# A change to a kernel

A Trainium2 kernel in raw Bass. Each change is traced through the code before it is run; then its result is given, and at the end why.

## The inputs

From the reference program:

~~~python
D_MODEL = 1024
BATCH = 1
SEQ = 1024
DEPTH = 2
GRID_W = 64
CTX_LEN = 256
N_GROUPS = 4
GROUP_W = D_MODEL // N_GROUPS
MIX_W = N_GROUPS * GROUP_W
N_H = 4
HEAD_DIM = GROUP_W // N_H
ROT_DIM = HEAD_DIM // 2
ROPE_THETA = 10000.0
Q_BLOCK = 128
DIFF_QK = HEAD_DIM // 2
MLA_Q_RANK = D_MODEL // 4
MLA_KV_RANK = D_MODEL // 8
MLA_NOPE = HEAD_DIM
MLA_ROPE = ROT_DIM
GLA_DK = HEAD_DIM // 2
GLA_GATE_RANK = 16
GLA_GATE_NORM = 16.0
RET_DK = HEAD_DIM // 2
CHUNK = 64
FFN_HIDDEN = -(-8 * D_MODEL // (3 * 256)) * 256
RMS_EPS = 1e-6
IN_SIZES = (
    N_H * 2 * DIFF_QK, N_H * 2 * DIFF_QK, N_H * HEAD_DIM,
    MLA_Q_RANK, MLA_KV_RANK, MLA_ROPE,
    N_H * GLA_DK, N_H * GLA_DK, N_H * HEAD_DIM, N_H * HEAD_DIM,
    GLA_GATE_RANK, GLA_GATE_RANK,
    N_H * RET_DK, N_H * RET_DK, N_H * HEAD_DIM, N_H * HEAD_DIM,
)
IN_WIDTH = sum(IN_SIZES)
IN_SPLITS = tuple(int(s) for s in np.cumsum(IN_SIZES)[:-1])
kernel_name = 'hybrid_parallel_group_dit_trunk'
def setup_inputs(seed: int = 0) -> dict:
    key = jax.random.key(seed)
    ks = jax.random.split(key, 22)
    def nrm(k, shape, s):
        return jax.random.normal(k, shape, jnp.float32) * s
    eps = 2.0 ** (-5.0 - np.arange(N_H))
    ret_logit = jnp.asarray(np.log((1.0 - eps) / eps).astype(np.float32))
    return {
        'x': nrm(ks[0], (BATCH, SEQ, D_MODEL), 1.0),
        'c': nrm(ks[1], (BATCH, D_MODEL), 1.0),
        'ctx': nrm(ks[2], (BATCH, CTX_LEN, D_MODEL), 1.0),
        'c_ctx': nrm(ks[3], (D_MODEL,), 1.0),
        'ada_w': nrm(ks[4], (DEPTH, D_MODEL, 6 * D_MODEL), 0.5 * D_MODEL ** -0.5),
        'ada_b': nrm(ks[5], (DEPTH, 6 * D_MODEL), 0.02),
        'norm_g': 1.0 + nrm(ks[6], (DEPTH, 4, D_MODEL), 0.02),
        'w_in': nrm(ks[7], (DEPTH, D_MODEL, IN_WIDTH), D_MODEL ** -0.5),
        'diff_lam': nrm(ks[8], (DEPTH, 4, DIFF_QK), 0.1),
        'diff_norm': 1.0 + nrm(ks[9], (DEPTH, HEAD_DIM), 0.02),
        'mla_q_norm': 1.0 + nrm(ks[10], (DEPTH, MLA_Q_RANK), 0.02),
        'mla_kv_norm': 1.0 + nrm(ks[11], (DEPTH, MLA_KV_RANK), 0.02),
        'mla_w_uq': nrm(ks[12], (DEPTH, MLA_Q_RANK, N_H * (MLA_NOPE + MLA_ROPE)), MLA_Q_RANK ** -0.5),
        'mla_w_ukv': nrm(ks[13], (DEPTH, MLA_KV_RANK, N_H * (MLA_NOPE + HEAD_DIM)), MLA_KV_RANK ** -0.5),
        'gla_w_gate': nrm(ks[14], (DEPTH, 2, GLA_GATE_RANK, N_H * GLA_DK), GLA_GATE_RANK ** -0.5),
        'gla_b_gate': nrm(ks[15], (DEPTH, 2, N_H * GLA_DK), 0.1),
        'gla_norm': 1.0 + nrm(ks[16], (DEPTH, HEAD_DIM), 0.02),
        'ret_decay': ret_logit + nrm(ks[17], (DEPTH, 2, N_H), 0.01),
        'ret_norm': 1.0 + nrm(ks[18], (DEPTH, HEAD_DIM), 0.02),
        'w_out': nrm(ks[19], (DEPTH, MIX_W, D_MODEL), MIX_W ** -0.5),
        'ffn_w_in': nrm(ks[20], (DEPTH, D_MODEL, 2 * FFN_HIDDEN), D_MODEL ** -0.5),
        'ffn_w_out': nrm(ks[21], (DEPTH, FFN_HIDDEN, D_MODEL), FFN_HIDDEN ** -0.5),
    }
def setup_inputs(seed=0):
    import zlib
    import numpy as np
    out = dict(_drawn_inputs(seed))
    spreads = {}
    factors = {'diff_lam': 5.914,
     'diff_norm': 8.0,
     'mla_q_norm': 8.0,
     'mla_kv_norm': 8.0,
     'gla_b_gate': 5.286,
     'gla_norm': 8.0,
     'ret_norm': 8.0}
    for name, (base, spread) in spreads.items():
        noise = np.random.default_rng([zlib.crc32(name.encode()), seed]).standard_normal(out[name].shape)
        drawn = base * np.exp(spread * noise) if base else spread * noise
        out[name] = jnp.asarray(drawn.astype(out[name].dtype))
    for name, factor in factors.items():
        out[name] = (out[name] * factor).astype(out[name].dtype)
    return out
~~~

## The kernel

This version passes the check below. Parts that the changes do not touch are left out, as marked.

~~~python
from contextlib import ExitStack
import concourse.bass as bass
from concourse import mybir
F32 = mybir.dt.float32
F32R = mybir.dt.float32r
ALU = mybir.AluOpType
ACT = mybir.ActivationFunctionType
AX = mybir.AxisListType
P = 128
BANK = 512
D = 1024
KD = D // P
CTX, LAT = 256, 1024
N = CTX + LAT
NT = N // P
CT = CTX // P
DEPTH = 2
NH = 4
HD = 64
DK = 32
# ... lines 21 to 26 left out
HID = 2816
KH = HID // P
EPS = 1e-6
GATE_NORM = 16.0
# ... lines 31 to 34 left out
IN_W = 0
# ... lines 36 to 38 left out
IN_CHUNKS = 8
IN_C = IN_W // IN_CHUNKS
ADA_FIRST = 2 * KD
# ... lines 42 to 46 left out
R_H = 0
R_A = KD * N
# ... lines 49 to 54 left out
R_GZ = R_VD + NT * 256
R_B = R_GZ + 2 * N
ARENA = 50048
H_LO, H_HI = R_H, R_A
MIX_LO, MIX_HI = R_H, ARENA - KD * N
FFN_T = BANK
# ... lines 61 to 67 left out
def build(nc, t):
    ctx = ExitStack()
    with ctx:
        def sb(name, shape):
            return ctx.enter_context(nc.sbuf_tensor(name, shape, F32))
        made = {}
        def sem(name):
            if name not in made:
                made[name] = ctx.enter_context(nc.semaphore(name))
            return made[name]
# ... lines 78 to 80 left out
        xdram = nc.dram_tensor("xdram", [P, KD, N], F32).ap()
# ... lines 82 to 84 left out
        def region(start, *dims, parts=P, dtype=F32):
            size = 1
            for d in dims:
                size *= d
            assert start + size <= ARENA
            key = (start, size, dtype is F32R)
            if key not in placed:
                name = f"{'part' if dtype is F32R else 'region'}_{start}_{size}"
                placed[key] = nc.alloc_sbuf_tensor_at(name, [P, size], dtype, offset=arena_at + 4 * start)
            a = placed[key][0:parts, :]
            if len(dims) == 2:
                a = a.rearrange("p (a b) -> p a b", a=dims[0])
            if len(dims) == 3:
                a = a.rearrange("p (a b c) -> p a b c", a=dims[0], b=dims[1])
            if len(dims) == 4:
                a = a.rearrange("p (a b c d) -> p a b c d", a=dims[0], b=dims[1], c=dims[2])
            return a
        def region_r(start, *dims):
            return region(start, *dims, dtype=F32R)
        psum = ctx.enter_context(nc.psum_tensor("psum", [P, 8 * BANK], F32))
        def bank(b, n=BANK, parts=P):
            return psum[0:parts, b * BANK:b * BANK + n]
        ident = sb("ident", [P, P])
        ones = sb("ones", [P, P])
        eps = sb("eps", [P, 1])
# ... lines 110 to 121 left out
        mods_v = mods[:].rearrange("p (l w k s) -> p l w k s", l=DEPTH, w=6, k=KD)
# ... lines 123 to 145 left out
        def handover(who, eng):
            turn[who] += 1
            eng.drain().then_inc(sem("stage_done"), 1)
            eng.wait_ge(sem("stage_done"), 5 * turn[who])
        def first_token(layer, last_part):
# ... lines 151 to 183 stand in the diff
            mixers = l + (j > 0)
# ... lines 185 to 197 stand in the diff
        _at = [R_H + 2 * IN_W]
        def take(*dims, parts=P):
            size = 1
            for d in dims:
                size *= d
# ... lines 203 to 214 left out
        T_SS, T_SR, T_RS, T_RT = (take(NT, 2) for _ in range(4))
# ... lines 216 to 247 left out
        ST_R = take(NT, 2, HD)
        edge = take(2 * P)
        assert _at[0] <= ARENA
        ST_G = region(R_GZ, NC, 2, HD)
# ... lines 252 to 254 left out
        A_PM = [take(N) for _ in range(2)]
        A_PD = [take(N) for _ in range(2)]
        A_PW = take(N)
# ... lines 258 to 278 left out
        def att_tiles(count, eng, slot):
            def tile(i, first):
                for m in range(SLOTS):
                    def half(j):
# ... lines 283 to 304 left out
        class Att:
            def __init__(self, first, count, base, nk, steps):
                self.first, self.count, self.base, self.nk = first, count, base, nk
                self.pieces = att_pieces(nk)
                self.per = sum(p is not None for p in self.pieces)
                self.steps = steps
# ... lines 311 to 316 left out
            def bank(self, q, p):
                return TURNED + (self.per * q + p) % 2
            def has(self, at):
                return at is not None and self.pieces[at[2]] is not None
        def att_loops(l):
# ... lines 322 to 326 left out
            out.append(Att(CT, NT - CT, NT if l else CT, NT, steps))
            return out
        _at[0] = R_A
        F_HM = [take(D) for _ in range(NT)]
# ... lines 331 to 337 stand in the diff
        PREP_CHUNKS = NT // 2
        FIN_CHUNKS = (7, 3)
        prep_chunk = [ADA_FIRST // ADA_M, ADA_FIRST // ADA_M + PREP_CHUNKS + FIN_CHUNKS[0]]
# ... lines 341 to 357 left out
        FREE = {
            "pe": dict(in_made1=10, yb_made=2, gate_made=1,
                       up_made=1),
            "act": dict(in_kept0=2, yb_kept=2,
                        silu_done=1, proj_out=16),
# ... lines 363 to 368 left out
        block = ctx.enter_context(nc.Block())
        @block.sync
        def _(sp):
# ... lines 372 to 383 left out
            def first_modulation():
                for c in range(ADA_FIRST // ADA_M):
                    sp.dma_start(region(R_H + c * ADA_M * D, ADA_M * D), t["ada_w"][c]).then_inc(sem(f"ada0_in{c}"), 16)
                handover("sp", sp)
            def small(l):
                for dst, src in ((wuq, t["w_uq"][l]), (wukv, t["w_ukv"][l]), (bgate[:], t["b_gate"][l]),
# ... lines 390 to 392 left out
                    sp.dma_start(dst, src).then_inc(sem("small_in"), 16)
                sp.wait_ge(sem("wgate_zero"), l + 1)
                for d in range(2):
                    sp.dma_start(wgate[d * GR:(d + 1) * GR, d, :], t["w_gate"][l, :, d, :]).then_inc(sem("small_in"), 16)
            def load_win(l, u, s):
# ... lines 398 to 419 stand in the diff
                    sp.wait_ge(sem("half_made"), l * NT + n - SLOTS_IN + 1)
                src = t["ada_w"][prep_chunk[l] + n // 2].rearrange("p (k n) -> p k n", k=KD)
                sp.dma_start(P_ADA[n % SLOTS_IN], src[:, :, n % 2 * ADA_HALF:(n % 2 + 1) * ADA_HALF]
# ... lines 423 to 492 left out
            def finish(l):
                sp.dma_start(F_OUTG, t["out_g"][l].partition_broadcast(P)).then_inc(sem("outg_in"), 16)
                first, second = fin_batches(l)
                def load_tile(i):
# ... lines 497 to 500 left out
                    for dst, src in ((F_HM[i][:, 0:512], rows(att)), (F_HM[i][:, 512:1024], rows(scans)),
                                     (F_G[i][:, 0:256], rows(proj)[:, COL["gr"]:COL["gr"] + 256]),
                                     (F_G[i][:, 256:512], rows(proj)[:, COL["rg"]:COL["rg"] + 256])):
                        sp.dma_start(dst, src).then_inc(sem(f"fin_in{i % len(first)}"), 16)
# ... lines 505 to 517 left out
                handover("sp", sp)
            def project_back(l, block=None):
# ... lines 520 to 531 stand in the diff
            def hidden(l, block):
                with sp.Fori(0, KH) as u:
                    for half in range(2):
                        sp.wait_ge(sem(f"wf_ready{half}"), block[0] * KH + u + 1)
                        sp.dma_start(region(WF[half][0], KD * P), t["ffn_in"][l, u, half]
                                     ).then_inc(sem(f"wf_in{half}"), 16)
                handover("sp", sp)
# ... lines 539 to 554 left out
        def _(pe):
            mm = nc.tensor.matmul
            def mm3(out, a, b, start, stop):
                mm(out, a[0], b[0], start=start, stop=False)
                mm(out, a[0], b[1], start=False, stop=False)
                return mm(out, a[1], b[0], start=False, stop=stop)
# ... lines 561 to 570 left out
            def modulation_turn(out, rows, n_m):
                for m in range(n_m):
# ... lines 573 to 578 stand in the diff
                    modulation_rows(bank(c), region(R_H + c * ADA_M * D, KD, BANK)).then_inc(sem("ada0_made"), 1)
                pe.wait_ge(sem("ada0_kept"), ADA_FIRST // ADA_M)
# ... lines 581 to 602 stand in the diff
                with pe.Fori(0, IN_CHUNKS // 2) as u:
                    for s in range(2):
                        w = [region_r(at + s * KD * IN_C, KD, IN_C) for at in (WIN_HI, WIN_LO)]
# ... lines 606 to 853 left out
            def project_back(l, block=None):
                per, kk, src_at, _, w_at, units, chunks, t0, n = back(l, block)
                src = [region_r(at, KD if per == 1 else KH, N if per == 1 else FFN_T) for at in src_at]
                pieces = spans(t0) if per == 1 else [(0, n)]
                first = t0 if per == 1 else 0
                _, hi, lo = unit_slots(w_at, block, kk * P)
                with pe.Fori(0, KD // 2) as u:
                    for s in range(2):
                        for j in range(per):
                            slot = j if per == 2 else s
                            w = [region_r(at, kk, P) for at in (hi[slot], lo[slot])]
                            pe.wait_ge(sem("wb_ready"), units + per * (2 * u + s) + j + 3)
                            if j == 0:
                                pe.wait_ge(sem("yb_kept"), chunks + 2 * u + s + 1)
                            for a, m in pieces:
                                out = psum[:, 3 * s * BANK + a - first:3 * s * BANK + a - first + m]
                                for k in range(kk):
                                    last = mm3(out, [x[:, k, :] for x in w], [x[:, j * kk + k, a:a + m] for x in src],
                                               start=(j == 0 and k == 0), stop=(j == per - 1 and k == kk - 1))
                            last.then_inc(sem("yb_made"), 1)
                handover("pe", pe)
# ... lines 875 to 889 stand in the diff
            for l in range(DEPTH):
                project(l)
# ... lines 892 to 903 left out
        def _(act):
            activation = nc.scalar.activation
            free("act", act)
            act.wait_ge(sem("const_in"), 16 * 7)
# ... lines 908 to 950 stand in the diff
                    act.wait_ge(sem(f"win_in{s}"), 16 * (l * (IN_CHUNKS // 2) + c + 1))
                    nc.scalar.copy(region_r(WIN_HI + s * KD * IN_C, KD * IN_C), region(WIN_LO + s * KD * IN_C, KD * IN_C)
                                   ).then_inc(sem("win_hi"), 1)
                def chunk(u, s, is_last):
# ... lines 955 to 965 left out
                    act.dma_start(proj.rearrange("(t p) (c w) -> p t c w", p=P, w=IN_C)[:, :, 2 * u + s, :],
                                  region(WIN_OUT, NT, IN_C)).then_inc(sem("proj_out"), 16)
# ... lines 968 to 975 left out
            def prepare(l):
# ... lines 977 to 1005 left out
                def keep_products(i):
# ... lines 1007 to 1014 left out
                    root = T_RS[:, i, 1:2]
# ... lines 1016 to 1146 left out
            def attend(l):
                for a in att_loops(l):
# ... lines 1149 to 1159 left out
                    def keep_turned(i, q, p):
# ... lines 1161 to 1164 left out
                        first, end = a.pieces[p]
# ... lines 1166 to 1183 left out
            def finish(l):
                first, second = fin_batches(l)
                def square(i):
                    act.wait_ge(sem(f"fin_in{i % len(first)}"), 64 * (2 * l + i // len(first) + 1))
                    if i >= 2:
                        act.wait_ge(sem("fin_ss"), fin_base[l] + i - 1)
                    activation(F_SQ[i % 2], F_HM[i], ACT.Square).then_inc(sem("fin_sq"), 1)
                def roots(b):
                    i, end = b[0], b[-1] + 1
# ... lines 1193 to 1195 left out
                def gate(i):
# ... lines 1197 to 1226 left out
            def project_back(l, block=None):
                per, kk, _, dst_at, w_at, units, chunks, t0, n = back(l, block)
                raw, hi, _ = unit_slots(w_at, block, kk * P)
                def chunk(c, s, is_first):
                    for j in range(per):
# ... lines 1232 to 1235 left out
                        nc.scalar.copy(region_r(hi[slot], kk * P), region(raw[slot], kk * P)
                                       ).then_inc(sem("wb_hi"), 1)
                    if not is_first:
                        keep(c - 1, 1 - s)
# ... lines 1240 to 1246 stand in the diff
                for s in range(2):
                    chunk(s, s, s == 0)
                with act.Fori(1, KD // 2) as u:
# ... lines 1250 to 1253 left out
            def hidden(l, block):
                index, t0, n = block
                def part(u, half):
                    act.wait_ge(sem(f"wf_in{half}"), 16 * (index * KH + u + 1))
                    act.wait_ge(sem("up_made" if half else "gate_made"), index * KH + u + 1)
                    nc.scalar.copy(region_r(WF[half][1], KD * P), region(WF[half][0], KD * P)
                                   ).then_inc(sem(f"wf_hi{half}"), 1)
                def gate(u):
                    act.wait_ge(sem("gate_made"), index * KH + u + 2)
                    act.wait_ge(sem("up_done"), index * KH + u + 1)
                    activation(region(SILU_AT, n), bank(0, n), ACT.Silu).then_inc(sem("silu_done"), 1)
                def product_part(u):
                    act.wait_ge(sem("up_done"), index * KH + u + 2)
                    nc.scalar.copy(region_r(ACT_HI, KH, FFN_T)[:, u, 0:n], region(ACT_LO, KH, FFN_T)[:, u, 0:n]
                                   ).then_inc(sem("act_hi"), 1)
# ... lines 1269 to 1281 stand in the diff
            for l in range(DEPTH):
                project(l)
# ... lines 1284 to 1295 left out
        def _(dve):
# ... lines 1297 to 1333 left out
            def first_modulation():
# ... lines 1335 to 1342 left out
                keep_modulation(bank(4, 2 * ADA_FIRST), 0, ADA_FIRST)
                dve.drain()
                with_gain(0, 1, 0)
# ... lines 1346 to 1389 stand in the diff
                def part(c, s):
                    dve.wait_ge(sem("win_hi"), l * IN_CHUNKS + c + 1)
                    lo = WIN_LO + s * KD * IN_C
                    rest(region_r(lo, KD * IN_C), region(lo, KD * IN_C), region_r(WIN_HI + s * KD * IN_C, KD * IN_C)
# ... lines 1394 to 1422 left out
            def rotate(out, x, scratch, tok, nh, root=None):
                xc, xs = scratch
                half = DK // 2
# ... lines 1426 to 1636 left out
            def attend(l):
                for a in att_loops(l):
# ... lines 1639 to 1643 left out
                    def join_maps(i, h):
# ... lines 1645 to 1651 left out
                        first, other = A_PD[h % 2][:, 0:a.nk * P], A_PW[:, 0:a.nk * P]
# ... lines 1653 to 1676 left out
            def finish(l):
# ... lines 1678 to 1690 left out
                def scale(i):
# ... lines 1692 to 1712 left out
                first, second = fin_batches(l)
# ... lines 1714 to 1728 left out
                for ll, row, gain in (((0, 2, 1), (0, 4, 2), (0, 5, 3), (1, 1, 0)), ((1, 2, 1), (1, 4, 2), (1, 5, 3)))[l]:
                    with_gain(ll, row, gain)
                handover("dve", dve)
# ... lines 1732 to 1738 stand in the diff
                        dve.wait_ge(sem("wb_hi"), units + per * c + j + 1)
                        rest(region_r(lo[slot], kk * P), region(raw[slot], kk * P), region_r(hi[slot], kk * P)
                             ).then_inc(sem("wb_ready"), 1)
                def add(c):
                    dve.wait_ge(sem("sq_made"), chunks + c + 1)
                    v.tensor_tensor(total, total, new, ALU.add).then_inc(sem("sq_added"), 1)
# ... lines 1745 to 1747 left out
                v.tensor_copy(total, new).then_inc(sem("sq_added"), 1)
# ... lines 1749 to 1754 left out
            def hidden(l, block):
                index, t0, n = block
                def part(u, half):
                    dve.wait_ge(sem(f"wf_hi{half}"), index * KH + u + 1)
                    raw, hi, lo = WF[half]
                    rest(region_r(lo, KD * P), region(raw, KD * P), region_r(hi, KD * P)
                         ).then_inc(sem(f"wf_ready{half}"), 1)
                def product(u):
                    dve.wait_ge(sem("up_made"), index * KH + u + 2)
                    dve.wait_ge(sem("silu_done"), index * KH + u + 2)
                    x = region(ACT_LO, KH, FFN_T)[:, u, 0:n]
                    v.tensor_tensor(x, region(SILU_AT, n), bank(1, n), ALU.mult).then_inc(sem("up_done"), 1)
                    dve.wait_ge(sem("act_hi"), index * KH + u + 1)
# ... lines 1768 to 1778 stand in the diff
            for l in range(DEPTH):
                project(l)
# ... lines 1781 to 1792 left out
        def _(pool):
            def idle():
                handover("pool", pool)
# ... lines 1796 to 1845 left out
            def stage_queries(tok, c):
                for part, at in enumerate((Q_HI, Q_HI, R_QKD)):
                    for j in range(NH):
                        src = region_r(at, 2, NT, P)[j * DK:(j + 1) * DK, c, tok, :]
# ... lines 1850 to 1893 left out
            def prepare(l):
                def rotate(out, x, scratch, tok, nh):
                    xc, xs = scratch
                    half = DK // 2
# ... lines 1898 to 1902 left out
                for i in range(NT):
# ... lines 1904 to 1910 left out
                    rotate(T_RR, x[:, COL["rq"]:COL["rq"] + 8 * DK].rearrange("p (h d) -> p h d", h=8), T_S[2], i, 8)
# ... lines 1912 to 1919 stand in the diff
                prepare(l)
                scan(l)
# ... lines 1922 to 1929 stand in the diff
    tok = np.arange(LAT)
# ... lines 1931 to 1935 left out
    cos[CTX:] = np.tile(np.cos(ang), (1, 2))
    sin[CTX:] = np.tile(np.sin(ang), (1, 2))
# ... lines 1938 to 1946 left out
    at = np.arange(CH, dtype=np.float32)
# ... lines 1948 to 1997 left out
~~~

## The check

Each version is built for the chip and then run in the instruction-level simulator with its race detector on. The run must end, and the outputs must be finite and agree with the reference within bounds. A version can fail by a data race, a semaphore race, a deadlock, NaN or inf, wrong values, a read of memory that it has not written, or a refusal by the build. The simulator fills memory that was never written with NaN and refuses most reads of bytes that still belong to an earlier tile.

## Change 1, to the kernel above

~~~diff
--- before.py
+++ after.py
@@ -151,33 +151,74 @@
             return CTX if last_part and layer == DEPTH - 1 else 0
         def spans(c0):
             return [(c, min(BANK, N - c)) for c in range(c0, N, BANK)]
-        def streams(c0):
-            return ([(1, 0, CTX)] if c0 == 0 else []) + [(0, CTX, N)]
+        def streams(a, b):
+            return [(st, max(a, lo), min(b, hi)) for st, lo, hi in ((1, 0, CTX), (0, CTX, N)) if max(a, lo) < min(b, hi)]
         Y1 = R_A + KD * N
         X_AT = R_A + 2 * KD * N
-        NORMS = [dict(y=None, pre=0, layer=0, c0=0)]
-        for _l in range(DEPTH):
-            NORMS.append(dict(y=Y1, gate=2, gain=1, pre=3, layer=_l, c0=first_token(_l, True)))
-            NORMS.append(dict(y=R_H, gate=5, gain=3, pre=0 if _l < DEPTH - 1 else None, layer=_l,
-                              c0=first_token(_l, True)))
-        for _n in NORMS:
-            _n["pre_layer"] = _n["layer"] + (_n.get("gate") == 5)
-        sq_count, read_count, rs_count = [], [], []
-        _a = _b = _c = 0
-        for _n in NORMS:
-            sq_count.append(_a)
-            read_count.append(_b)
-            rs_count.append(_c)
-            _a += KD * (_n["pre"] is not None)
-            _b += KD * (_n["pre"] is not None) + (_n["y"] is not None)
-            _c += (_n["y"] is not None) + (_n["pre"] is not None)
-        SQ_SUM, SQ_NEW = H_HI, H_HI + N
-        N_SQ, N_TMP, N_RS = X_AT + KD * N, X_AT + (KD + 2) * N, X_AT + (KD + 4) * N
-        WIN_LO, WIN_HI, WIN_OUT = Y1, Y1 + 2 * KD * IN_C, Y1 + 4 * KD * IN_C
-        assert WIN_OUT + NT * IN_C <= R_B
         def blocks(l):
             before = len(spans(0)) if l else 0
             return [(before + j, a, n) for j, (a, n) in enumerate(spans(first_token(l, True)))]
+        class Renewal:
+            def __init__(self, layer, is_ffn, span, has_y, x_at, y_at):
+                self.is_ffn, self.has_y, self.x_at, self.y_at = is_ffn, has_y, x_at, y_at
+                self.a, self.b = span
+                self.n = self.b - self.a
+                self.layer, self.gate = layer, 5 if is_ffn else 2
+                self.pre_layer = layer + is_ffn if has_y else 0
+                self.pre = (0 if is_ffn or not has_y else 3) if self.pre_layer < DEPTH else None
+                self.index = len(RENEWALS)
+                self.grown = sum(r.has_y for r in RENEWALS)
+                self.given = sum(r.pre is not None for r in RENEWALS)
+                self.summed = layer + (len(blocks(0)) if layer else 0) + (1 + sum(
+                    r.is_ffn and r.layer == layer for r in RENEWALS) if is_ffn else 0)
+                RENEWALS.append(self)
+            def x(self, k):
+                return region(self.x_at, KD, N)[:, k, self.a:self.b]
+            def y(self, k):
+                return region(self.y_at, KD, N)[:, k, self.a:self.b]
+            def y_root(self):
+                at = 4 * BANK + (0 if self.is_ffn else self.a - first_token(self.layer, True))
+                return psum[:, at:at + self.n]
+            def x_root(self):
+                at = (7 if self.has_y else 5) * BANK
+                return psum[:, at:at + self.n]
+        RENEWALS = []
+        Renewal(0, False, (0, N), False, X_AT, Y1)
+        for _l in range(DEPTH):
+            for _ffn in (False, True):
+                for _, _a, _n in blocks(_l):
+                    Renewal(_l, _ffn, (_a, _a + _n), True, H_HI if _ffn else R_H, R_H if _ffn else H_HI)
+        def renewals(l, is_ffn):
+            return [r for r in RENEWALS if r.has_y and r.layer == l and r.is_ffn == is_ffn]
+        def alone(i):
+            if i == 0:
+                return RENEWALS[0]
+            return renewals((i - 1) // 2, False)[0] if i % 2 else renewals((i - 1) // 2, True)[-1]
+        class Weave:
+            def __init__(self, r, first, per):
+                units = -(-KD // per)
+                self.r, self.y_rooted = r, first
+                self.grow = {k: first + 1 + k // per for k in range(KD)}
+                self.square = {k: u + 1 for k, u in self.grow.items()}
+                self.x_summed = first + units + 3
+                self.scale = {k: self.x_summed + 1 + k // per for k in range(KD)}
+                self.round = {k: u + 1 for k, u in self.scale.items()}
+                self.rest = {k: u + 2 for k, u in self.scale.items()}
+                assert (self.rest if r.pre is not None else self.square)[KD - 1] < KH
+        def woven(l, block):
+            j = block[0] - blocks(l)[0][0]
+            if j:
+                return [Weave(renewals(l, True)[j - 1], 1, 3 if block[2] == FFN_T else 2)]
+            return [Weave(r, 1 + 9 * i, 3 if r.n == FFN_T else 4) for i, r in enumerate(renewals(l, False)[1:])]
+        def steps_at(when, u):
+            return [k for k in range(KD) if when[k] == u]
+        def sum_totals(r):
+            lone = [alone(i) for i in range(2 * DEPTH + 1)]
+            return sum(q.pre is not None and q not in lone for q in RENEWALS[:r.index])
+        def squares_at(block):
+            return (Y1, Y1 + N) if block is None else (H_HI, H_HI + N)
+        WIN_LO, WIN_HI, WIN_OUT = Y1, Y1 + 2 * KD * IN_C, Y1 + 4 * KD * IN_C
+        assert WIN_OUT + NT * IN_C <= R_B
         def back(l, block=None):
             j = 0 if block is None else block[0] - (len(spans(0)) if l else 0) + 1
             done = l * (len(spans(0)) + 1) + j
@@ -185,13 +226,13 @@
             units = KD * (2 * done - mixers)
             if block is None:
                 c0 = first_token(l, True)
-                return 1, KD, (MIX_HI, MIX_LO), Y1, R_A + 2 * N, units, KD * done, c0, N - c0
+                return 1, KD, (MIX_HI, MIX_LO), H_HI, Y1 + 2 * N, units, KD * done, c0, N - c0
             return 2, KH // 2, (ACT_HI, ACT_LO), R_H, W_AT, units, KD * done, block[1], block[2]
         def unit_slots(w_at, block, size):
-            second = w_at + 5 * size if block is None else H_HI + 2 * N if block[1] + block[2] == N else w_at
+            second = w_at + 5 * size if block is None else w_at
             return [w_at, second], [w_at + (1 + i) * size for i in range(2)], [w_at + (3 + i) * size for i in range(2)]
         assert W_AT + 5 * UNIT <= ARENA
-        assert R_A + 2 * N + 6 * KD * P <= Y1
+        assert Y1 + 2 * N + 6 * KD * P <= MIX_HI
         WF = [[W_AT + (3 * half + i) * KD * P for i in range(3)] for half in range(2)]
         SILU_AT = W_AT + 6 * KD * P
         assert SILU_AT + FFN_T <= ARENA
@@ -331,7 +372,7 @@
         F_G = [take(512) for _ in range(NT)]
         F_SQ, F_OUTG = [take(D) for _ in range(2)], take(D)
         F_SS, F_SR, F_RS, F_RT = (take(NT, 16) for _ in range(4))
-        ADA_ROWS0 = region(R_B, ADA_FIRST * P)
+        ADA_ROWS0 = region(X_AT + KD * N, ADA_FIRST * P)
         F_ADA = [take(KD, BANK) for _ in range(2)]
         F_ROWS = take(BANK)
         assert _at[0] <= MIX_HI
@@ -398,22 +439,10 @@
                 sp.dma_start(region(WIN_LO + s * KD * IN_C, KD * IN_C), t["w_in"][l, 2 * u + s]
                              ).then_inc(sem(f"win_in{s}"), 16)
             def norm(i):
-                n = NORMS[i]
-                c0 = n["c0"]
-                src = t["x"] if i <= 1 else xdram
-                for k in range(KD):
-                    sp.dma_start(region(X_AT, KD, N)[:, k, c0:N], src[:, k, c0:N]).then_inc(sem(f"x_in{k}"), 16)
-                if n["pre"] == 0:
+                r = alone(i)
+                if r.pre == 0:
                     for s in range(2):
-                        load_win(n["pre_layer"], 0, s)
-                if n["y"] is not None:
-                    last = n["pre"] is None
-                    for k in range(KD):
-                        sp.wait_ge(sem("x_new"), (i - 1) * KD + k + 1)
-                        xk = region(X_AT, KD, N)[:, k, c0:N]
-                        dst = t["out"][:, k, :] if last else xdram[:, k, c0:N]
-                        sp.dma_start(dst, xk).then_inc(sem("x_out"), 16)
-                    sp.wait_ge(sem("x_out"), 16 * KD * i)
+                        load_win(r.pre_layer, 0, s)
                 handover("sp", sp)
             def load_half(l, n):
                 if n >= SLOTS_IN:
@@ -520,12 +549,12 @@
                 per, kk, _, _, w_at, units, _, _, _ = back(l, block)
                 w = t["w_out"] if block is None else t["ffn_out"]
                 raw = unit_slots(w_at, block, kk * P)[0]
-                alone = int(raw[0] == raw[1])
+                single = int(raw[0] == raw[1])
                 with sp.Fori(0, KD // 2) as u:
                     for s in range(2):
                         for j in range(per):
                             slot = j if per == 2 else s
-                            sp.wait_ge(sem("wb_ready"), units + per * (2 * u + s) + j + 1 + alone)
+                            sp.wait_ge(sem("wb_ready"), units + per * (2 * u + s) + j + 1 + single)
                             sp.dma_start(region(raw[slot], kk * P), w[l, 2 * u + s, :, j * kk * P:(j + 1) * kk * P]
                                          ).then_inc(sem(f"wb_in{slot}"), 16)
                 handover("sp", sp)
@@ -573,6 +602,7 @@
                     last = mm(out[:, 2 * m:2 * m + 2], rows[:, m * P:(m + 1) * P], sel[:], start=True, stop=True)
                 return last
             def first_modulation():
+                sum_x(RENEWALS[0])
                 pe.wait_ge(sem("sil_ready"), 1)
                 for c in range(ADA_FIRST // ADA_M):
                     pe.wait_ge(sem(f"ada0_in{c}"), 16)
@@ -581,22 +611,26 @@
                 pe.wait_ge(sem("sel_ready"), 1)
                 modulation_turn(bank(4), ADA_ROWS0, ADA_FIRST).then_inc(sem("ada0_turned"), 1)
                 handover("pe", pe)
+            def sum_x(r):
+                for k in range(KD):
+                    pe.wait_ge(sem("sq_ready"), r.given * KD + k + 1)
+                    for c in range(0, r.n, BANK):
+                        w = min(BANK, r.n - c)
+                        last = mm(r.x_root()[:, c:c + w], ones[:], r.y(k)[:, c:c + w], start=(k == 0), stop=(k == KD - 1))
+                last.then_inc(sem("x_summed"), 1)
+            def sum_y(r):
+                a, b = (r.a, r.b) if r.is_ffn else (first_token(r.layer, True), N)
+                total = region(squares_at(r.is_ffn or None)[0], N)
+                for c in range(a, b, BANK):
+                    w = min(BANK, b - c)
+                    last = mm(psum[:, 4 * BANK + c - a:4 * BANK + c - a + w], ones[:], total[:, c:c + w], start=True, stop=True)
+                last.then_inc(sem("y_summed"), 1)
             def norm(i):
-                n = NORMS[i]
-                c0 = n["c0"]
-                if n["y"] is not None:
-                    for c, w in spans(c0):
-                        last = mm(psum[:, c - c0:c - c0 + w], ones[:], region(SQ_SUM, N)[:, c:c + w], start=True, stop=True)
-                    last.then_inc(sem("sq_read"), 1)
-                if n["pre"] is not None:
-                    if n["y"] is not None:
-                        pe.wait_ge(sem("rstd_ready"), rs_count[i] + 1)
-                    for k in range(KD):
-                        pe.wait_ge(sem("sq_ready"), sq_count[i] + k + 1)
-                        for c, w in spans(c0):
-                            last = mm(psum[:, c - c0:c - c0 + w], ones[:], region(N_SQ, 2, N)[:, k % 2, c:c + w],
-                                      start=(k == 0), stop=(k == KD - 1))
-                        last.then_inc(sem("sq_read"), 1)
+                r = alone(i)
+                if r.has_y:
+                    sum_y(r)
+                    if r.pre is not None:
+                        sum_x(r)
                 handover("pe", pe)
             def project(l):
                 h = [region_r(at, KD, N) for at in (H_HI, H_LO)]
@@ -875,15 +909,28 @@
             def hidden(l, block):
                 index, t0, n = block
                 h = [region_r(at, KD, N) for at in (H_HI, H_LO)]
-                with pe.Fori(0, KH) as u:
-                    for half in range(2):
-                        w = [region_r(at, KD, P) for at in WF[half][1:]]
-                        pe.wait_ge(sem(f"wf_ready{half}"), index * KH + u + 2)
-                        pe.wait_ge(sem("up_done" if half else "silu_done"), index * KH + u + 1)
-                        for k in range(KD):
-                            last = mm3(bank(half, n), [x[:, k, :] for x in w], [x[:, k, t0:t0 + n] for x in h],
-                                       start=(k == 0), stop=(k == KD - 1))
-                        last.then_inc(sem("up_made" if half else "gate_made"), 1)
+                def units(start, end):
+                    with pe.Fori(start, end) as u:
+                        for half in range(2):
+                            w = [region_r(at, KD, P) for at in WF[half][1:]]
+                            pe.wait_ge(sem(f"wf_ready{half}"), index * KH + u + 2)
+                            pe.wait_ge(sem("up_done" if half else "silu_done"), index * KH + u + 1)
+                            for k in range(KD):
+                                last = mm3(bank(half, n), [x[:, k, :] for x in w], [x[:, k, t0:t0 + n] for x in h],
+                                           start=(k == 0), stop=(k == KD - 1))
+                            last.then_inc(sem("up_made" if half else "gate_made"), 1)
+                done = 0
+                for w_ in woven(l, block):
+                    r = w_.r
+                    if r.is_ffn:
+                        sum_y(r)
+                    if r.pre is not None:
+                        units(done, w_.x_summed)
+                        done = w_.x_summed
+                        pe.wait_ge(sem("sq_total"), sum_totals(r) + 1)
+                        pe.wait_ge(sem("h_normed"), r.given * KD)
+                        mm(r.x_root(), ones[:], r.y(0), start=True, stop=True).then_inc(sem("x_summed"), 1)
+                units(done, KH)
                 handover("pe", pe)
             first_modulation()
             norm(0)
@@ -908,43 +955,44 @@
             act.wait_ge(sem("const_set"), 1)
             activation(sil[:, 0:2 * KD], sil_in[:], ACT.Silu).then_inc(sem("sil_ready"), 1)
             def first_modulation():
+                for k in range(KD):
+                    square(RENEWALS[0], k)
+                root(RENEWALS[0].x_root(), "x_summed", 0, "x_root")
                 for c in range(ADA_FIRST // ADA_M):
                     act.wait_ge(sem("ada0_made"), c + 1)
                     nc.scalar.copy(ADA_ROWS0[:, c * BANK:(c + 1) * BANK], bank(c)
                                    ).then_inc(sem("ada0_kept"), 1)
                 handover("act", act)
+            def root(r_at, summed, count, name):
+                act.wait_ge(sem(summed), count + 1)
+                activation(r_at, r_at, ACT.Ln, scale=1.0 / D, bias=eps[:, 0:1])
+                act.drain()
+                activation(r_at, r_at, ACT.Exp, scale=-0.5).then_inc(sem(name), 1)
+            def square(r, k):
+                if r.has_y:
+                    act.wait_ge(sem("x_new"), r.grown * KD + k + 1)
+                else:
+                    act.wait_ge(sem(f"x_in{k // 2}"), 16)
+                activation(r.y(k), r.x(k), ACT.Square).then_inc(sem("sq_ready"), 1)
+            def round_h(r, k):
+                act.wait_ge(sem("h_normed"), r.given * KD + k + 1)
+                m = mods_v[:, r.pre_layer]
+                for st, a, b in streams(r.a, r.b):
+                    last = activation(region_r(H_HI, KD, N)[:, k, a:b], region(R_H, KD, N)[:, k, a:b], ACT.Identity,
+                                      bias=m[:, r.pre, k, st:st + 1])
+                last.then_inc(sem("h_made"), 1)
             def norm(i):
-                n = NORMS[i]
-                c0 = n["c0"]
-                reads = read_count[i]
-                passes = [p for p in ("y", "pre") if n[p] is not None]
-                for pas, which in enumerate(passes):
-                    if which == "y":
-                        reads += 1
-                    else:
+                r = alone(i)
+                if r.has_y:
+                    c0 = first_token(r.layer, True)
+                    root(r.y_root() if r.is_ffn else psum[:, 4 * BANK:4 * BANK + N - c0], "y_summed", r.summed, "y_root")
+                if r.pre is not None:
+                    if r.has_y:
                         for k in range(KD):
-                            if n["y"] is None:
-                                act.wait_ge(sem(f"x_in{k}"), 16 * (i + 1))
-                            else:
-                                act.wait_ge(sem("x_new"), (i - 1) * KD + k + 1)
-                            if k >= 2:
-                                act.wait_ge(sem("sq_read"), reads + k - 1)
-                            activation(region(N_SQ, 2, N)[:, k % 2, c0:N], region(X_AT, KD, N)[:, k, c0:N], ACT.Square
-                                       ).then_inc(sem("sq_ready"), 1)
-                        reads += KD
-                    act.wait_ge(sem("sq_read"), reads)
-                    r = region(N_RS + pas * N, N)
-                    activation(r[:, c0:N], psum[:, 0:N - c0], ACT.Ln, scale=1.0 / D, bias=eps[:, 0:1])
-                    act.drain()
-                    activation(r[:, c0:N], r[:, c0:N], ACT.Exp, scale=-0.5).then_inc(sem("rstd_ready"), 1)
-                if n["pre"] is not None:
+                            square(r, k)
+                        root(r.x_root(), "x_summed", r.given, "x_root")
                     for k in range(KD):
-                        act.wait_ge(sem("h_normed"), KD * i + k + 1)
-                        hk, hi = region(R_H, KD, N)[:, k, :], region_r(H_HI, KD, N)[:, k, :]
-                        m = mods_v[:, n["pre_layer"]]
-                        for st, a, b in streams(c0):
-                            last = activation(hi[:, a:b], hk[:, a:b], ACT.Identity, bias=m[:, n["pre"], k, st:st + 1])
-                        last.then_inc(sem("h_made"), 1)
+                        round_h(r, k)
                 handover("act", act)
             def project(l):
                 def part(c, s):
@@ -1240,7 +1288,7 @@
                 def keep(c, s):
                     act.wait_ge(sem("sq_added"), chunks + c + 1)
                     act.wait_ge(sem("yb_made"), units + per * (c + 1) + 2)
-                    activation(region(SQ_NEW, N)[:, t0:t0 + n], psum[:, 3 * s * BANK:3 * s * BANK + n], ACT.Square
+                    activation(region(squares_at(block)[1], N)[:, t0:t0 + n], psum[:, 3 * s * BANK:3 * s * BANK + n], ACT.Square
                                ).then_inc(sem("sq_made"), 1)
                     nc.scalar.copy(region(dst_at, KD, N)[:, c, t0:t0 + n], psum[:, 3 * s * BANK:3 * s * BANK + n]
                                    ).then_inc(sem("yb_kept"), 1)
@@ -1269,13 +1317,27 @@
                 part(0, 0)
                 part(0, 1)
                 activation(silu_warm[:], eps[:], ACT.Silu)
-                with act.Fori(1, KH) as u:
+                def renew(u):
+                    for w in woven(l, block):
+                        r = w.r
+                        if r.is_ffn and w.y_rooted == u:
+                            root(r.y_root(), "y_summed", r.summed, "y_root")
+                        if r.pre is not None:
+                            for k in steps_at(w.square, u):
+                                square(r, k)
+                            if w.x_summed == u:
+                                root(r.x_root(), "x_summed", r.given, "x_root")
+                            for k in steps_at(w.round, u):
+                                round_h(r, k)
+                for u in range(1, KH):
                     part(u, 0)
                     gate(u - 1)
+                    renew(u - 1)
                     part(u, 1)
                     product_part(u - 1)
                 gate(KH - 1)
                 product_part(KH - 1)
+                renew(KH - 1)
                 handover("act", act)
             first_modulation()
             norm(0)
@@ -1346,44 +1408,48 @@
                 handover("dve", dve)
             def rest(lo, x, hi):
                 return v.tensor_tensor(lo, x, hi.bitcast(F32), ALU.subtract)
-            def rest_of_h(i, k, c0):
-                dve.wait_ge(sem("h_made"), KD * i + k + 1)
-                shift = mods_v[:, NORMS[i]["pre_layer"], NORMS[i]["pre"], k]
-                for st, a, b in streams(c0):
+            def grow(r, ks):
+                dve.wait_ge(sem("y_root"), r.summed + 1)
+                for k in ks:
+                    v.tensor_tensor(r.y(k), r.y(k), r.y_root(), ALU.mult)
+                dve.drain()
+                for k in ks:
+                    dve.wait_ge(sem(f"x_in{k // 2}"), 16 * (r.index + 1))
+                    for st, a, b in streams(r.a, r.b):
+                        x = region(r.x_at, KD, N)[:, k, a:b]
+                        last = v.scalar_tensor_tensor(out=x, in0=region(r.y_at, KD, N)[:, k, a:b],
+                                                      scalar=mods_v[:, r.layer, r.gate, k, st:st + 1], in1=x,
+                                                      op0=ALU.mult, op1=ALU.add)
+                    last.then_inc(sem("x_new"), 1)
+            def scale_h(r, k):
+                if k == 0:
+                    dve.wait_ge(sem("x_root"), r.given + 1)
+                    if r.has_y:
+                        dve.wait_ge(sem("x_out"), 16 * KD * (r.grown + 1))
+                scale = mods_v[:, r.pre_layer, r.pre + 1, k]
+                for st, a, b in streams(r.a, r.b):
+                    last = v.scalar_tensor_tensor(out=region(R_H, KD, N)[:, k, a:b], in0=region(r.x_at, KD, N)[:, k, a:b],
+                                                  scalar=scale[:, st:st + 1], in1=r.x_root()[:, a - r.a:b - r.a],
+                                                  op0=ALU.mult, op1=ALU.mult)
+                last.then_inc(sem("h_normed"), 1)
+            def rest_of_h(r, k):
+                dve.wait_ge(sem("h_made"), r.given * KD + k + 1)
+                shift = mods_v[:, r.pre_layer, r.pre, k]
+                for st, a, b in streams(r.a, r.b):
                     v.scalar_tensor_tensor(out=region_r(H_LO, KD, N)[:, k, a:b], in0=region(R_H, KD, N)[:, k, a:b],
                                            scalar=shift[:, st:st + 1], in1=region_r(H_HI, KD, N)[:, k, a:b].bitcast(F32),
                                            op0=ALU.add, op1=ALU.subtract)
             def norm(i):
-                n = NORMS[i]
-                c0 = n["c0"]
-                x, h = region(X_AT, KD, N), region(R_H, KD, N)
-                if n["y"] is not None:
-                    y, r = region(n["y"], KD, N), region(N_RS, N)
-                    dve.wait_ge(sem("rstd_ready"), rs_count[i] + 1)
+                r = alone(i)
+                if r.has_y:
                     for k in range(KD):
-                        tmp = region(N_TMP, 2, N)[:, k % 2, :]
-                        v.tensor_tensor(tmp[:, c0:N], y[:, k, c0:N], r[:, c0:N], ALU.mult)
-                        dve.wait_ge(sem(f"x_in{k}"), 16 * (i + 1))
-                        dve.drain()
-                        for st, a, b in streams(c0):
-                            last = v.scalar_tensor_tensor(out=x[:, k, a:b], in0=tmp[:, a:b],
-                                                          scalar=mods_v[:, n["layer"], n["gate"], k, st:st + 1],
-                                                          in1=x[:, k, a:b], op0=ALU.mult, op1=ALU.add)
-                        last.then_inc(sem("x_new"), 1)
-                if n["pre"] is not None:
-                    pas = int(n["y"] is not None)
-                    r = region(N_RS + pas * N, N)
-                    dve.wait_ge(sem("rstd_ready"), rs_count[i] + pas + 1)
+                        grow(r, [k])
+                if r.pre is not None:
                     for k in range(KD):
-                        dve.wait_ge(sem(f"x_in{k}"), 16 * (i + 1))
-                        scale = mods_v[:, n["pre_layer"], n["pre"] + 1, k]
-                        for st, a, b in streams(c0):
-                            last = v.scalar_tensor_tensor(out=h[:, k, a:b], in0=x[:, k, a:b], scalar=scale[:, st:st + 1],
-                                                          in1=r[:, a:b], op0=ALU.mult, op1=ALU.mult)
-                        last.then_inc(sem("h_normed"), 1)
+                        scale_h(r, k)
                         if k >= 1:
-                            rest_of_h(i, k - 1, c0)
-                    rest_of_h(i, KD - 1, c0)
+                            rest_of_h(r, k - 1)
+                    rest_of_h(r, KD - 1)
                 handover("dve", dve)
             def project(l):
                 v.memset(wgate, 0.0).then_inc(sem("wgate_zero"), 1)
@@ -1732,7 +1798,7 @@
             def project_back(l, block=None):
                 per, kk, _, _, w_at, units, chunks, t0, n = back(l, block)
                 raw, hi, lo = unit_slots(w_at, block, kk * P)
-                total, new = (region(at, N)[:, t0:t0 + n] for at in (SQ_SUM, SQ_NEW))
+                total, new = (region(at, N)[:, t0:t0 + n] for at in squares_at(block))
                 def chunk(c, s):
                     for j in range(per):
                         slot = j if per == 2 else s
@@ -1768,11 +1834,24 @@
                     rest(region_r(ACT_LO, KH, FFN_T)[:, u, 0:n], x, region_r(ACT_HI, KH, FFN_T)[:, u, 0:n])
                 part(0, 0)
                 part(0, 1)
-                with dve.Fori(1, KH) as u:
+                def renew(u):
+                    for w in woven(l, block):
+                        r = w.r
+                        ks = steps_at(w.grow, u)
+                        if ks:
+                            grow(r, ks)
+                        if r.pre is not None:
+                            for k in steps_at(w.scale, u):
+                                scale_h(r, k)
+                            for k in steps_at(w.rest, u):
+                                rest_of_h(r, k)
+                for u in range(1, KH):
                     part(u, 0)
                     part(u, 1)
                     product(u - 1)
+                    renew(u - 1)
                 product(KH - 1)
+                renew(KH - 1)
                 handover("dve", dve)
             first_modulation()
             norm(0)
@@ -1912,8 +1991,43 @@
                     rotate(T_RM[i % 2], x[:, COL["mr"]:COL["mr"] + DK].unsqueeze(1), T_S[1], i, 1
                            ).then_inc(sem("rest_roped"), 1)
                 handover("pool", pool)
+            def load_x(r):
+                if r.has_y and r.is_ffn:
+                    pool.wait_ge(sem("y_summed"), r.summed + 1)
+                src = xdram if r.is_ffn or r.layer else t["x"]
+                for k in range(0, KD, 2):
+                    pool.dma_start(r.x(slice(k, k + 2)), src[:, k:k + 2, r.a:r.b]).then_inc(sem(f"x_in{k // 2}"), 16)
+            def store_x(r, k):
+                pool.wait_ge(sem("x_new"), r.grown * KD + k + 1)
+                dst = t["out"][:, k, r.a - CTX:r.b - CTX] if r.pre is None else xdram[:, k, r.a:r.b]
+                pool.dma_start(dst, r.x(k)).then_inc(sem("x_out"), 16)
+            def norm(i):
+                r = alone(i)
+                if r.has_y:
+                    load_x(r)
+                    for k in range(KD):
+                        store_x(r, k)
+                    pool.wait_ge(sem("x_out"), 16 * KD * (r.grown + 1))
+                handover("pool", pool)
+            def hidden(l, block):
+                rs = [w.r for w in woven(l, block)]
+                for r in rs:
+                    load_x(r)
+                for r in rs:
+                    for k in range(KD):
+                        store_x(r, k)
+                        if r.pre is not None:
+                            pool.wait_ge(sem("sq_ready"), r.given * KD + k + 1)
+                            if k:
+                                nc.gpsimd.tensor_tensor(r.y(0), r.y(0), r.y(k), ALU.add)
+                                last = pool.drain()
+                    if r.pre is not None:
+                        last.then_inc(sem("sq_total"), 1)
+                pool.wait_ge(sem("x_out"), 16 * KD * (rs[-1].grown + 1))
+                handover("pool", pool)
+            load_x(RENEWALS[0])
             idle()
-            idle()
+            norm(0)
             pool.wait_ge(sem("const_in"), 16 * 7)
             for l in range(DEPTH):
                 idle()
@@ -1922,8 +2036,12 @@
                 stack(l)
                 attend(l)
                 finish(l)
-                for _ in range(3 + 2 * len(blocks(l))):
+                idle()
+                norm(2 * l + 1)
+                for block_ in blocks(l):
+                    hidden(l, block_)
                     idle()
+                norm(2 * l + 2)
 def constants():
     import numpy as np
     c = {"c_ident": np.eye(P, dtype=np.float32)}
~~~

### Trace

1. The diff in order.
 - `streams` takes a span. `NORMS` becomes `Renewal`/`RENEWALS`, with `Weave`, `alone` and `squares_at`.
 - The mixer output moves to H_HI and its weights to `Y1 + 2 * N`. FFN weights use one raw slot.
 - `ADA_ROWS0` moves to `X_AT + KD * N`.
 - SP loses the x loads and stores.
 - PE gains `sum_x`, `sum_y` and a single woven matmul into bank 7.
 - ACT gains `root`, `square`, `round_h` and `renew`.
 - DVE gains `grow`, `scale_h` and `renew`.
 - Pool gains `load_x`, `store_x`, `norm` and `hidden`, using x_in0..3, x_out and sq_total.

2. Layout numbers: H_LO = 0, H_HI = 10240, Y1 = 20480, X_AT = 30720, MIX_HI = 39808. Mixer squares take 20480..23040. Weights start at 23040 and take six pieces of 1024, ending at 29184. `ADA_ROWS0` takes 40960..43008, under 50048. The first ada chunks end at 16384, below the squares at Y1. IN_C is 344, so the WIN_LO loads end at 25984, below x at 30720. No overlap in the opening stages.

3. The renewal list. Layer 0 blocks are (0,512), (512,512), (1024,256); layer 1 blocks are (256,512), (768,512). Indices: 0 is the opening; 1, 2, 3 are the layer 0 mixer renewals; 4, 5, 6 are the FFN ones; 7, 8 and 9, 10 belong to layer 1. Execution is norm(1) with index 1; hidden block 0 with 2 and 3; hidden block 1 with 4; hidden block 2 with 5; norm(2) with 6. The order matches `grown` and `given`. `summed` gives 0 for the mixer, then 1, 2, 3, and layer 1 starts at 1 + 3 = 4, equal to the four earlier y_summed increments.

4. Does in-place use of x lose data? For a mixer renewal x is in R_H and y in H_HI. `square` writes `r.y(k)` after x_new, when `grow` has consumed y. `scale_h` overwrites x only after x_root, which follows every square, and after x_out reaches `16 * KD * (r.grown + 1)`. `round_h` writes H_HI after h_normed, so the sum has already read the squares. For FFN the places swap: `load_x` waits `y_summed`, so the total at H_HI is read before x lands there. These accesses are ordered.

5. PSUM. The mixer y root fills banks 4 to 6 and lives through hidden block 0, where the projections write banks 0 and 1. The x root is in bank 7. Could the second woven matmul overwrite a root still in use? PE waits `h_normed >= r.given * KD`, which is completion of every earlier `scale_h`. The opening root uses banks 5 to 7, while ada products use 0 to 3 and the turn uses bank 4. No collision.

6. Is there a deadlock in hidden block 0? For index 2, first = 1 and per = 3: grow at 2,3,4; squares at 3,4,5; x_summed = 7; scale at 8,9,10; round at 9,10,11; rest at 10,11,12. For index 3, first = 10 and per = 4: grow 11,12; squares 12,13; x_summed 15; scale 16,17; rest 18,19, under 22. PE runs units 0..6, then needs sq_total, whose squares come in ACT turn 5 at latest. ACT turn 7 needs that matmul, and PE needs nothing from ACT turn 7 before it. DVE scale 8 needs the root of ACT turn 7. ACT turn u takes x_new or h_normed from DVE turn u-1. DVE's next parts need ACT turn u to finish, and DVE turn u-1 is already behind them. The chain advances.

7. Pool adds. `nc.gpsimd.tensor_tensor(r.y(0), r.y(0), r.y(k), ALU.add)` uses SBUF only, after sq_ready, with `pool.drain()` after each. k = 1 makes `last` before it is used. Each core adds on its own partitions, so no cross-core read arises. The operands are legal and written.

8. Now x_out. Could index 3's stores meet index 2's wait at `16 * 8 * 2`? Store 3 needs x_new from DVE turn 11; DVE already passed the x_out wait in turn 8. Here the order holds through the DVE queue.

9. The same question for x_in. Pool in `hidden` runs `for r in rs: load_x(r)`. In layer 0 block 0, rs is [index 2, index 3]. `load_x` waits only when `r.is_ffn`, which is false for both. So pool issues four DMAs for columns 512..1024 on x_in0..x_in3, then at once four for columns 1024..1280 on the same four semaphores. After index 1 each stands at 32. `grow` for index 2 waits `sem(f"x_in{k // 2}"), 16 * (r.index + 1)` = 48; index 3 waits 64.

10. Does a line hold index 3's load until the 48 is consumed? DVE reaches index 2's grow in turn 2, after y_root, and nothing feeds back to pool between the two loops. Both DMAs on x_in0 are therefore in flight together. Increments toward 48 can come partly from the later load. The Trainium skill's DMA page says each of 16 engines posts its own +1, completion is not FIFO per issuing engine, and two DMAs in flight on one semaphore can let a wait pass early. DVE would then read `x` in columns 512..1024 before all of it landed. Pool being a single queue does not order them.

11. Is it present elsewhere? Layer 1 block 3 weaves only index 8, and each FFN block weaves one renewal. Between stages, x_in is consumed before the handover. The old code had one load per x_in semaphore per stage. Only the layer 0 pair overlaps, but it runs on every execution.

12. Weighing: layout, PSUM, stage counts and the woven schedule all close. The x_in wait at 48 can be met by increments of two unordered DMAs, and a detector of semaphore races should meet it when hidden block 0 starts. Stale x is the consequence of the same fault and would come after it. The remaining doubt is whether the detector treats DMAs of one pool queue as ordered; if it did, a pass would be expected. The forecast is a semaphore race on x_in0..x_in3.

Verdict before the run: it fails with a semaphore race (chance of passing: 27 in 100).

### Result

The version failed with a semaphore race.

~~~text
SemaphoreRace: DVE (I-14753) waits for semaphore $216 x_in0 >= 48, which can be met by Pool (I-18231) (incremented it to 48) and also by Pool (I-18235) (incremented it to 64): on hardware the wait may pass after either.
~~~

## Trying a fix

Steps 9 and 10 found it: DVE's wait for `x_in0` >= 48 is the one in `grow` for index 2; Pool's I-18231 (to 48) and I-18235 (to 64) are the index 2 and index 3 loads. `load_x` must order each load after the previous load's full count on its semaphore.

~~~diff
--- before.py
+++ after.py
@@ -1997,4 +1997,6 @@
                 src = xdram if r.is_ffn or r.layer else t["x"]
                 for k in range(0, KD, 2):
+                    if r.index:
+                        pool.wait_ge(sem(f"x_in{k // 2}"), 16 * r.index)
                     pool.dma_start(r.x(slice(k, k + 2)), src[:, k:k + 2, r.a:r.b]).then_inc(sem(f"x_in{k // 2}"), 16)
             def store_x(r, k):
~~~

Pool now issues index 3's load on each semaphore only after 48 is reached, so its increments follow the ones DVE counts, for `x_in0` to `x_in3` alike. Each semaphore gets one load per renewal in index order, so `16 * r.index` is reachable without any other engine, and no deadlock is added. `x_out` is held by DVE's `x_new`. The remaining risk is a hidden fault in the woven renewals or the numerical bounds, which were not reached before. Chance of passing: 77 in 100.

The patched version passed the check.

The pass confirms that nothing else in the change fails in the simulator; the patched version was not run on a chip. The patch cures the fault: Pool issues renewal 3's load on a semaphore only after renewal 2's has landed there. It gives up that overlap, and Pool's queue stops at each wait in turn. At the other renewals the earlier loads had already been waited for, so the new wait orders nothing more there.

## Why change 1 failed

The deciding rule: an increment that a wait does not count is safe when it is ordered after the wait, or after the increments that the wait counted. Renewal 3's load was ordered after neither. That DMAs sharing a semaphore can fill each other's count is in the Trainium skill's DMA page, which reports stale data observed on trn2, so a chip can be harmed. Before the change, DVE passed its waits before the stage's handover, and SP loaded again only after it.

The trace in hindsight. Steps 9 and 10 decided it, naming the semaphores, the value 48 and the missing feedback. Step 2 is false in "No overlap in the opening stages." The opening squares use `Y1`, 20480 to 30720, and the `WIN_LO` loads take 20480 to 25984, so they share bytes; `sum_x` before PE's handover in `first_modulation` orders them. Its width 344 rests on left-out lines for `IN_W`, though the reference's sizes give 2752 / 8 = 344. The result settles step 12's doubt for this wait: the detector does not treat the increments of these two DMAs of Pool's queue as ordered. The patched version's pass agrees with steps 4 to 8 finding no other fault, in the simulator only.

To carry over. When a change issues several batches of loads ahead and each batch has a wait of its own, check for each shared semaphore that the next batch is started on it only after the consumer's wait for the earlier batch, or after that batch's full count has arrived.
